# A change to a kernel

A Trainium2 kernel in Tile. Each change is traced through the code before it is run; then its result is given, and at the end why.

## The inputs

From the reference program:

~~~python
D_MODEL = 1024
BATCH = 1
SEQ = 256
DEPTH = 2
HEAD_DIM = 64
EPS = 1e-6
SWA_Q_HEADS = 8
SWA_KV_HEADS = 2
SWA_GROUP = SWA_Q_HEADS // SWA_KV_HEADS
WINDOW = 128
BLOCK = 128
SWA_WIDTH = SWA_Q_HEADS * HEAD_DIM
KV_WIDTH = SWA_KV_HEADS * HEAD_DIM
SSM_WIDTH = D_MODEL // 2
SSM_GROUP_CH = 16
SSM_GROUPS = SSM_WIDTH // SSM_GROUP_CH
SSM_STATE = 64
DT_MIN = 0.001
DT_MAX = 0.1
EVEN_IN = SWA_WIDTH + 2 * KV_WIDTH + SSM_WIDTH
EVEN_MIX = SWA_WIDTH + SSM_WIDTH
SB_HEADS = D_MODEL // HEAD_DIM
SB_WIDTH = SB_HEADS * HEAD_DIM
SB_BLOCK = 128
D_FF = -(-8 * D_MODEL // (3 * 256)) * 256
N_EVEN = (DEPTH + 1) // 2
N_ODD = DEPTH // 2
DEPTH_2 = 1
GLA_HEADS = 4
GLA_DK = 64
GLA_DV = 128
GLA_LOWRANK = 16
GLA_TAU = 16.0
GLA_CHUNK = 64
MOBA_HEADS = 8
MOBA_DH = 64
MOBA_BLOCK = 256
MOBA_TOPK = 3
MOBA_QCHUNK = 128
REL_BUCKETS = 32
REL_MAX_DIST = 128
MEM_LEN = 256
MEM_HEADS = 4
MEM_DH = 128
N_GROUPS = 4
EXPERTS_PER_GROUP = 8
N_EXPERTS = N_GROUPS * EXPERTS_PER_GROUP
def setup_inputs(seed=0):
    out = dict(first_inputs(seed))
    for name, value in second_inputs(seed + 1).items():
        if name != "x":
            out[name + "_2"] = value
    return out
def setup_inputs(seed=0):
    import zlib
    import numpy as np
    out = dict(_drawn_inputs(seed))
    spreads = {}
    factors = {'even_norm': 3.682,
     'q_norm': 5.761,
     'k_norm': 8.0,
     'sinks': 4.31,
     'ssm_a_re': 56.502,
     'ssm_c_im': 2.692,
     'ssm_b_glu': 8.0,
     'odd_norm': 2.729,
     'g_mem_2': 8.0,
     'g_mix_2': 3.109,
     'b_alpha_2': 3.601,
     'g_gla_head_2': 3.69,
     'g_cross_2': 8.0,
     'b_router_group_2': 28.896,
     'b_router_expert_2': 57.288,
     'g_final_2': 8.057,
     'g_moe_2': 8.0,
     'w_router_group_2': 2.77,
     'w_router_expert_2': 2.835}
    for name, (base, spread) in spreads.items():
        noise = np.random.default_rng([zlib.crc32(name.encode()), seed]).standard_normal(out[name].shape)
        drawn = base * np.exp(spread * noise) if base else spread * noise
        out[name] = __import__('jax').numpy.asarray(drawn.astype(out[name].dtype))
    for name, factor in factors.items():
        out[name] = (out[name] * factor).astype(out[name].dtype)
    return out
~~~

## The kernel

This version passes the check below. Parts that the changes do not touch are left out, as marked.

~~~python
import math
from contextlib import ExitStack
import numpy as np
import concourse.bass as bass
import concourse.tile as tile
from concourse import mybir
F32 = mybir.dt.float32
F32R = mybir.dt.float32r
BF16 = mybir.dt.bfloat16
I32 = mybir.dt.int32
AF = mybir.ActivationFunctionType
OP = mybir.AluOpType
AX = mybir.AxisListType
PSUM = bass.MemoryType.PSUM
P = 128
# ... lines 16 to 37 left out
class K:
    def __init__(self, tc, a, out, stop=None):
        self.tc, self.nc, self.a, self.out, self.stop = tc, tc.nc, a, out, stop
        self.ctx = ExitStack()
        self.tg = 0
    def pool(self, name, bufs=1, ctx=None, **kw):
        if kw.get("space") != bass.MemoryType.DRAM:
            kw["reuse_waits"] = "tile"
        return (ctx or self.ctx).enter_context(self.tc.tile_pool(name=name, bufs=bufs, **kw))
    def b8_of(self, pool):
        return lambda: pool.tile([P, 2048], F32, tag="b8", name="b8")
    def b8(self, name, dt=F32):
        self.nt += 1
        t = self.trot[self.nt % len(self.trot)]()
        return t if dt == F32 else t.bitcast(dt)
    def ps(self, name="ps"):
        return self.psum.tile([P, 512], F32, tag="ps", name=name)
    def accs(self, ctx):
        pool = self.pool("acc", 1, ctx, space=PSUM)
        return [[pool.tile([P, 512], F32, name=f"acc{t}{c}") for c in range(2)] for t in range(2)]
    def pa(self, name):
        return self.psa.tile([P, 512], F32, tag="pa", name=name)
    def mm(self, out, lhsT, rhs, start, stop, **kw):
        self.lastmm = self.nc.tensor.matmul(out, lhsT, rhs, start=start, stop=stop, **kw).ins
# ... lines 62 to 69 left out
    def load(self, src):
        n1, n2 = src.shape[1], src.shape[2]
        w = self.wtile(n1, n2)
        with self.after(*self.queue):
            ins = self.nc.sync.dma_start(w, src).ins
        if self.queue:
            self.queue = [ins]
        return w
    def wtile(self, n1, n2):
        self.nw += 1
        return self.wrot[self.nw % len(self.wrot)]().rearrange("p (a b) -> p a b", a=n1)
    def grow(self, name, nw, nh, nt, ctx=None):
        ctx = ctx or self.ctx
        keep = self.wrot, self.hrot, self.trot
        def back():
            self.wrot, self.hrot, self.trot = keep
        ctx.callback(back)
        if nw:
            wpool = self.pool(name + "w", nw, ctx)
            self.wrot, self.nw = [lambda: wpool.tile([P, 2048], F32, tag="w", name="w")] * nw + self.wrot, -1
# ... lines 90 to 92 left out
        if nt:
            self.trot, self.nt = [self.b8_of(self.pool(name + "t", nt, ctx))] * nt + self.trot, -1
    def base(self):
        ctx = ExitStack()
        keep = self.wrot, self.hrot, self.nw, self.nh
        def back():
            self.wrot, self.hrot, self.nw, self.nh = keep
        ctx.callback(back)
        self.wrot, self.hrot, self.nw, self.nh = self.wbase, self.hbase, -1, -1
# ... lines 102 to 105 left out
    def after(self, *ins):
        st = ExitStack()
        for i in ins:
            st.enter_context(self.tc.issue_after(i))
        return st
    def split(self, w):
# ... lines 112 to 115 left out
        with self.after(*self.hold):
            self.last = self.put_split(h, l, w, self.low)
        return h, l
    def load_cols(self, w, c0):
        return self.load(w[:, c0:c0 + 256].rearrange("(k p) n -> p k n", p=P))
    def wcols(self, w, c0):
        t = self.load(w[:, c0:c0 + 256].rearrange("(k p) n -> p k n", p=P))
        return [self.split(t[:, :, f * P:(f + 1) * P]) for f in range(2)]
    def wcolk(self, w, c0):
        t = self.load(w[:, c0:c0 + 256].rearrange("(k p) n -> p k n", p=P))
        return [self.split(t[:, 4 * c:4 * c + 4]) for c in range(2)]
    def wrows(self, w, r0):
        t = self.load(w[r0:r0 + 256, :].rearrange("(k p) n -> p k n", p=P))
        return [self.split(t[:, f:f + 1]) for f in range(2)]
    def wquad(self, w, c0):
        t = self.load(w[:, c0:c0 + 512].rearrange("(k p) n -> p k n", p=P))
# ... lines 132 to 135 left out
    def rsqrt(self, y, v, scale, pool, v2=None):
        V = self.nc.vector
# ... lines 138 to 141 left out
        if v2 is not None:
# ... lines 143 to 146 left out
        V.tensor_scalar(yi, x.bitcast(I32), 1, None, op0=OP.arith_shift_right)
# ... lines 148 to 165 left out
            junk = self.junkp.tile([P, 512], BF16, tag="junk", name="junk")
            self.nc.scalar.activation(junk, xt[:, c * 512:(c + 1) * 512], AF.Square, scale=1.0 / 32,
                                      accum_out=ss[:, c:c + 1])
        r = self.small.tile([P, 1], F32, tag="rstd", name="rstd")
        self.rsqrt(r, ss[:, 0:1], None, self.small, ss[:, 1:2])
        return r
# ... lines 172 to 178 stand in the diff
        for k in ks or range(nk):
            if not isinstance(wp, tuple):
                self.mm(out, wp[:, k, fs], xp[:, k], first and k == 0, k == nk - 1)
                continue
            self.mm3(out, (wp[0][:, k, fs], wp[1][:, k, fs]), (xp[0][:, k], xp[1][:, k]),
                     first and k == 0, k == nk - 1, skip_group_check=ks is not None)
    def gemm_ts(self, ps, halves, xp, cs=(0, 1)):
        for c in cs:
            wp = halves[c]
            for t in range(2):
                tk = slice(t * P, (t + 1) * P)
# ... lines 190 to 197 left out
    def ffn(self, x, i):
        nc, a = self.nc, self.a
        V = nc.vector
        wg, wu, wd = a["ffn_w_gate"][i], a["ffn_w_up"][i], a["ffn_w_down"][i]
        n = DFF // 256
        def gate_up(j):
            ld = [self.load_cols(w, j * 256) for w in (wg, wu)]
            return [[self.split(t[:, :, f * P:(f + 1) * P]) for t in ld] for f in range(2)]
        with self.base():
            w0 = gate_up(0)
        nrm = self.norm = Norm(self, x, a["ffn_norm"][i], "fx")
        xp = nrm.xp
        yield
# ... lines 211 to 216 stand in the diff
                return hq[j], self.wrows(wd, j * 256)
            for j in range(n):
                wp = gate_up(j) if j else w0
                ps = [self.ps("gu") for _ in range(2)]
                for ks in ((range(4), range(4, 8)) if j == 0 else (range(8),)):
                    for f in range(2):
                        for c in range(2):
                            self.gemm_ws(ps[f][:, c * S:(c + 1) * S], wp[f][c], xp, ks=ks, first=c == 0)
                            if j + f + c + ks[0] == 0:
# ... lines 226 to 238 left out
                if 0 < j < n - 1:
                    piece = down(j - 1)
                    for t in range(2):
                        self.accumulate(acc, [piece], t, j == 1, False)
            self.nh = -1
            late = [down(n - 2), down(n - 1)]
            self.finish(x, acc, late, False)
# ... lines 246 to 253 stand in the diff
        for c in cs:
            cols = slice(c * 512, (c + 1) * 512)
            for i, (l, w) in enumerate(k):
                if not isinstance(w, tuple):
                    self.mm(acc[t][c], l[:, ts], w[:, 0, cols], first and i == 0, last and i == len(k) - 1)
                    continue
                (lh, ll), (wh, wl) = l, w
                self.mm3(acc[t][c], (lh[:, ts], ll[:, ts]), (wh[:, 0, cols], wl[:, 0, cols]),
                         first and i == 0, last and i == len(k) - 1)
    def out_proj(self, x, pieces, mp, skew=1, hooks=(), acc=None):
        ctx = ExitStack()
        acc = acc or self.accs(ctx)
        n = len(mp) // 2
        late = []
        for j in range(n):
# ... lines 269 to 271 left out
            if j < n - 1 - skew:
                for t in range(2):
                    self.accumulate(acc, [piece], t, j == 0, False)
            else:
                late.append(piece)
        self.finish(x, acc, late, len(late) == n)
        ctx.close()
    def finish(self, x, acc, late, first):
        self.norm = None
        self.pre_next()
        def done(t, c):
            self.residual(x, acc, t, c)
# ... lines 284 to 287 left out
        for i, piece in enumerate(late):
            self.accumulate(acc, [piece], 0, first and i == 0, i == len(late) - 1)
        self.accumulate(acc, late, 1, first, True, (0,))
# ... lines 291 to 293 left out
        self.accumulate(acc, late, 1, first, True, (1,))
        done(1, 1)
    def even(self, x):
        nc, a = self.nc, self.a
        V = nc.vector
        ctx = ExitStack()
# ... lines 300 to 308 left out
        keep = self.wrot
        h = self.hrot[0]
        s5.bd = [h().bitcast(F32).rearrange("p (s b q) -> p s b q", s=16, b=4) for c in range(2)]
        self.wrot, self.nw = [lambda: h().bitcast(F32)] * 2 + self.wbase, -1
# ... lines 313 to 319 left out
        for f in range(2):
            cs = slice(f * P, (f + 1) * P)
            nc.sync.dma_start(tu[0][:, :, cs], w[:, 768:1024][:, cs].rearrange("(k p) n -> p k n", p=P))
        with self.after(self.made):
# ... lines 324 to 334 left out
        xT = self.xtile("l", "ex").rearrange("p (k n) -> p k n", k=8)
        for j in range(4):
# ... lines 337 to 341 left out
            ks = slice(2 * j, 2 * j + 2)
            if j % 2 == 0:
                turned = V.tensor_tensor(xT[:, ks], pv, gc[:, ks, None].to_broadcast([P, 2, S]), op=OP.mult).ins
            else:
                for i in range(2):
                    nc.scalar.activation(xT[:, 2 * j + i], pv[:, i], AF.Copy, scale=gc[:, 2 * j + i:2 * j + i + 1])
        with self.after(turned):
# ... lines 349 to 352 left out
        for j in range(2):
            for f in range(2):
                self.gemm_ws(pu[j][:, f * S:(f + 1) * S], tu[j], xT, f=f)
            if j == 0:
                with self.after(self.lastmm):
# ... lines 358 to 368 left out
        for j in range(3):
            pq = self.pa("qkv")
            wt = self.load_cols(w, j * 256)
            for t in range(2):
                if 2 * j + t == 3:
                    s5.states_in(0)
                    first = self.lastmm
                for k in range(8):
                    with self.after(*([first] if 2 * j + t >= 3 else [])):
                        self.mm(pq[:, t * 256:(t + 1) * 256], xT[:, k, t * P:(t + 1) * P], wt[:, k], k == 0, k == 7)
# ... lines 379 to 400 left out
        self.wrot, self.nw = self.wbase, -1
        wos = [heads_rows(0)]
        wglu = self.load(a["ssm_w_glu"][0].rearrange("(k p) n -> p k n", p=P))
# ... lines 404 to 407 left out
        with self.after(s5.last):
# ... lines 409 to 445 left out
        self.wrot = keep
        hkeep = self.hrot
        self.hrot, self.nh = [lambda: hp.tile([P, 2048], F32R, tag="wh", name="wh")] * 3 + [lambda: keep[0]().bitcast(F32R)], -1
        self.hold = [s5.last]
        late = [[self.split(wt[:, f:f + 1]) for f in range(2)] for wt in wos[2:]]
        self.hrot, self.hold = hkeep, [nxt]
        self.xgbuf = lambda: self.r8("xg")
# ... lines 453 to 458 stand in the diff
        nc = self.nc
        ss = pool.tile([P, 2, 10], F32, tag="qss", name="qss")
        junk = self.junkp.tile([P, 512], BF16, tag="junk", name="junk").bitcast(F32)
        for sq, hs in ((qT, slice(0, 8)), (junk, slice(8, 10))):
            sq = sq.rearrange("p k n -> p (k n)") if hs.start == 0 else sq
            sq = sq.rearrange("p (t h d) -> p t h d", t=2, d=64)
# ... lines 465 to 474 left out
        for t in range(2):
            ts = slice(t * P, (t + 1) * P)
# ... lines 477 to 484 left out
            for c in range(2):
                pr = slice(64 * c, 64 * c + 64)
                nc.scalar.activation(kT[pr, :, c, ts], pk[pr, 0:256].rearrange("p (k n) -> p k n", k=2), AF.Copy)
    def swa(self, pool, t, qT, kT, v, sink8, rq, mix):
        nc = self.nc
        ts = slice(t * P, (t + 1) * P)
# ... lines 491 to 506 left out
    def soft_exp(self, pool, s, nh, nk, score, bias, scale, sink8, rq=None):
# ... lines 508 to 513 left out
        for h0 in range(0, nh, per):
# ... lines 515 to 517 left out
            if bias is None:
# ... lines 519 to 527 left out
        if rq is not None:
# ... lines 529 to 532 left out
        if sink8 is not None:
# ... lines 534 to 539 left out
        if sink8 is not None:
# ... lines 541 to 546 left out
    def transpose_p(self, pool, dst, s, den, nh, nk):
# ... lines 548 to 550 left out
        for c in range(0, nh, 4):
            hs = slice(c, c + 4)
# ... lines 553 to 561 left out
    def odd(self, x):
        nc, a = self.nc, self.a
        V = nc.vector
# ... lines 565 to 570 left out
        ctx = ExitStack()
# ... lines 572 to 584 left out
        for c in (0, 2, 4, 5):
            cs = slice(c * P, (c + 1) * P)
            nc.gpsimd.affine_select(out=self.sbmask[:, cs], in_=self.sbmask[:, cs], pattern=[[1, P]],
# ... lines 588 to 621 left out
        for i in range(8):
# ... lines 623 to 635 left out
            for c in range(2):
                pr = slice(64 * c, 64 * c + 64)
# ... lines 638 to 645 left out
        self.out_proj(x, lambda j: self.wrows(wo, j * 256), self.ktiles(mix), hooks=hooks,
                      acc=[[self.ps("acc") for _ in range(2)] for _ in range(2)])
        pctx.close()
        ctx.close()
    def stick(self, pp, q, k, v, mix, i):
        nc = self.nc
        V = nc.vector
# ... lines 653 to 664 left out
        V.scalar_tensor_tensor(sp, zv, 0.0, e, op0=OP.max, op1=OP.add)
        for cs, n in ((slice(512, 768), P), (slice(0, 512), S)):
            d = sp[:, cs].rearrange("p (c n) -> p c n", n=n)[:, :, 0:P]
            V.tensor_tensor(d, d, self.before[:, None, :].to_broadcast([P, 2, P]), op=OP.mult)
            split = self.put_split(sh[:, cs], sl[:, cs], sp[:, cs])
        yield
        for s in (sh, sl):
# ... lines 672 to 674 left out
            self.mm(z1, self.ntri, s1, False, s is sl, skip_group_check=True)
        for s in (sh, sl):
            self.mm(z0, self.ntri, s[:, 0:512], False, s is sl, skip_group_check=True)
# ... lines 678 to 680 left out
        ps = z0
        for par in range(2):
            pr = slice(64 * par, 64 * par + 64)
            hs = slice((2 * i + par) * 64, (2 * i + par) * 64 + 64)
# ... lines 685 to 699 left out
        ps = self.pa("bt")
# ... lines 701 to 707 left out
    def mixer(self, x):
        nc, a = self.nc, self.a
        V, G = nc.vector, nc.gpsimd
# ... lines 711 to 716 left out
        ctx = ExitStack()
# ... lines 718 to 751 left out
        for g in range(2):
            pr = slice(64 * g, 64 * g + 64)
            nc.gpsimd.affine_select(out=self.causal64[pr], in_=self.causal64[pr], pattern=[[1, 64]],
                                    compare_op=OP.is_ge, fill=0.0, base=0, channel_multiplier=-1)
        G.tensor_tensor(self.wr, self.wr, self.gcol[:, :, None].to_broadcast([P, 8, 36]), op=OP.mult)
# ... lines 757 to 777 left out
        ps = self.ps("alr")
# ... lines 779 to 783 left out
        ps = self.ps("la")
# ... lines 785 to 788 left out
        for f in range(2):
            fs = slice(f * S, (f + 1) * S)
# ... lines 791 to 795 left out
        V.scalar_tensor_tensor(la, la, 0.0, d1, op0=OP.min, op1=OP.subtract)
        V.tensor_tensor_scan(cum, self.seg, la, 0.0, op0=OP.mult, op1=OP.add)
# ... lines 798 to 810 left out
        q, qs, ks, kl = [qb[:, i] for i in range(4)]
        V.scalar_tensor_tensor(two(q), two(psk[0]), 0.125, Rb, op0=OP.mult, op1=OP.mult)
        V.tensor_tensor(two(kr), two(psk[1]), Rb, op=OP.mult)
        V.tensor_tensor(ks, kr, e2, op=OP.mult)
        V.tensor_tensor(qs, q, e1, op=OP.mult)
        V.tensor_tensor(kl, kr, e3, op=OP.mult)
        V.tensor_tensor(q, q, e4, op=OP.mult)
        og = mp.tile([P, 2, 4, S], F32R, name="og")
        gla = self.gla(mp, q, qs, ks, kl, vg, rg, e4, og)
# ... lines 820 to 857 left out
        for j in range(2):
            tw = [self.load(wpj[c][:, j * 512:(j + 1) * 512].rearrange("(k p) n -> p k n", p=P))
# ... lines 860 to 874 left out
        self.hrot, self.nh = [self.hrot[-1]] * 4 + [lambda v=v: v().bitcast(F32R) for v in self.trot[2:5]], -1
# ... lines 876 to 879 left out
    def moba(self, pool, t, qm, km, vm, bias, om):
        nk = P * (t + 1)
        ts = slice(t * P, (t + 1) * P)
        def score(o, h):
            pr = slice(64 * (h % 2), 64 * (h % 2) + 64)
# ... lines 885 to 888 left out
        ps = self.pa("mo")
# ... lines 890 to 896 left out
    def gla(self, mp, qe, qs, ks, kl, vg, rg, e4, og):
        nc = self.nc
        V = nc.vector
        def tok(t, f, n):
            return slice(f * S + (2 * t + n) * 64, f * S + (2 * t + n) * 64 + 64)
        att = []
        for par in range(2):
            pr = slice(64 * par, 64 * par + 64)
            ps = self.pa(f"ga{par}")
            pv = ps[:, 0:256].rearrange("p (t f c) -> p t f c", t=2, f=2)
            for t in range(2):
                for f in range(2):
                    for n in range(2):
                        sl = tok(t, f, n)
                        self.mm(pv[64 * n:64 * n + 64, t, f], ks[pr, sl], qs[pr, sl], True, True)
# ... lines 912 to 915 left out
        ps = self.pa("klT")
# ... lines 917 to 924 left out
        for n in range(3):
            t, cp = divmod(n, 2)
            cr = slice(64 * cp, 64 * cp + 64)
            for f in range(2):
                for par in range(2):
                    h = 2 * f + par
                    self.mm(pk[cp][64 * par:64 * par + 64, t * 256 + f * P:t * 256 + (f + 1) * P],
# ... lines 932 to 934 left out
        for n in (1, 2):
            t, cp = divmod(n, 2)
            for f in range(2):
                last = f * S + n * 64 + 63
                V.scalar_tensor_tensor(st[:, n, f], st[:, n - 1, f], e4[:, last:last + 1],
                                       pk[cp][:, t * 256 + f * P:t * 256 + (f + 1) * P],
# ... lines 941 to 944 left out
        for t in range(2):
            ps = self.pa("gi")
            for h in range(4):
                for n in range(2):
                    cr = slice(64 * n, 64 * n + 64)
# ... lines 950 to 952 left out
        for par in range(2):
            pr = slice(64 * par, 64 * par + 64)
            ps = self.pa("gx")
            pv = ps.rearrange("p (t f n) -> p t f n", t=2, f=2)
            for n in (1, 2, 3):
                t, cp = divmod(n, 2)
                for f in range(2):
                    self.mm(pv[64 * cp:64 * cp + 64, t, f], qe[pr, f * S + n * 64:f * S + n * 64 + 64],
# ... lines 961 to 971 left out
        for t in range(2):
            hs = slice(4 * t, 4 * t + 4)
# ... lines 974 to 976 left out
        for t in range(2):
# ... lines 978 to 980 left out
            sl = slice(t * P, (t + 1) * P)
            self.put_split(og[:, 0, :, sl], og[:, 1, :, sl], ps.rearrange("p (k n) -> p k n", k=4))
        yield
    def mem_norm(self):
        nc, a = self.nc, self.a
        self.memctx = ExitStack()
        self.early = [self.pool("e0", 1, side="right")]
        mem = self.early[0].tile([P, 2048], F32, tag="w", name="mem").rearrange("p (t n) -> p t n", t=2)
# ... lines 989 to 996 left out
        self.early.append(self.pool("e1", 1, side="right"))
# ... lines 998 to 1008 left out
    def mem(self, x):
        nc, a = self.nc, self.a
        V = nc.vector
# ... lines 1012 to 1021 left out
        ctx = ExitStack()
        self.grow("ch", 0, 4, 0, ctx)
# ... lines 1024 to 1033 left out
        lo = [self.load(wo[j * 256:(j + 1) * 256].rearrange("(k p) n -> p k n", p=P)) for j in range(2)]
# ... lines 1035 to 1074 left out
    def cross(self, pool, b, t, qT, k, v, om):
        ts = slice(t * P, (t + 1) * P)
# ... lines 1077 to 1082 left out
        ps = self.pa("co")
# ... lines 1084 to 1086 left out
        self.put_split(om[:, 0, :, ts], om[:, 1, :, ts], ps.rearrange("p (k n) -> p k n", k=4))
    def moe_loads(self):
        self.early = [lambda v=v: v.tile([P, 2048], F32, tag="w", name="w") for v in self.early] + [self.trot[-1]]
        self.first = []
        for i, w in enumerate(self.early):
            w = w().rearrange("p (k n) -> p k n", k=4)
# ... lines 1093 to 1099 stand in the diff
        V = self.nc.vector
        c = pool.tile([P, 2, n], F32, name="fo_c", tag=f"fo_c{n}")
        o = pool.tile([P, 2, n], F32, name=name)
        V.tensor_tensor_scan(c.rearrange("p t n -> p (t n)"), seg[:, 0:2 * n], ge.rearrange("p t n -> p (t n)"), 0.0,
                             op0=OP.mult, op1=OP.add)
        V.scalar_tensor_tensor(o, c, 1.0, ge, op0=OP.is_equal, op1=OP.mult)
# ... lines 1106 to 1108 left out
        V = nc.vector
# ... lines 1110 to 1118 left out
        V.tensor_reduce(m1, groups(el), axis=AX.X, op=OP.max)
        V.tensor_reduce(gm, gl, axis=AX.X, op=OP.max)
        V.tensor_tensor(groups(e32), groups(el), over(m1, 8), op=OP.is_ge)
        V.tensor_tensor(ge, gl, over(gm, 4), op=OP.is_ge)
# ... lines 1123 to 1125 left out
        V.tensor_reduce(m2, groups(em), axis=AX.X, op=OP.max)
        V.tensor_tensor(groups(o1), groups(o1), over(og, 8), op=OP.mult)
        V.tensor_tensor(groups(e32), groups(em), over(m2, 8), op=OP.is_ge)
        o2 = self.first_of(pool, e32, seg8, 32, "o2")
        V.tensor_tensor(groups(o2), groups(o2), over(og, 8), op=OP.mult)
        A, Wt = pool.tile([P, 2, 32], BF16, name="A"), t2("Wt", 32)
        V.tensor_tensor(A, o1, o2, op=OP.add)
# ... lines 1133 to 1139 left out
        V.tensor_tensor(p2, m2, m1, op=OP.subtract)
        nc.scalar.activation(p2, p2, AF.Exp)
        V.tensor_scalar(d, p2, 1.0, None, op0=OP.add)
        V.reciprocal(d, d)
        V.tensor_tensor(d, d, over(gs, 4), op=OP.mult)
        V.tensor_tensor(p2, d, p2, op=OP.mult)
        V.tensor_tensor(groups(Wt), groups(o1), over(d, 8), op=OP.mult)
        V.tensor_tensor(groups(o2), groups(o2), over(p2, 8), op=OP.mult)
        V.tensor_tensor(Wt, Wt, o2, op=OP.add)
        yield Wt
    def moe(self, x):
# ... lines 1151 to 1156 stand in the diff
        wr, br = self.wr, self.br
        yield
        ctx = ExitStack()
        b = self.wbase[0]
        self.queue = [self.lastdma]
        def w1(i):
            pool = self.pool(f"moew{i}", 1, ctx)
            return lambda: pool.tile([P, 2048], F32, tag="w", name="w")
# ... lines 1165 to 1172 stand in the diff
        seg4 = mp.tile([P, 8], F32)
        seg8 = mp.tile([P, 64], F32)
        for q, n in ((seg4, 4), (seg8, 8)):
            nc.gpsimd.memset(q, 1.0)
            nc.gpsimd.memset(q.rearrange("p (m n) -> p m n", n=n)[:, :, 0:1], 0.0)
        lg = mp.tile([P, 2, 36], F32, name="lg")
        pl = [self.ps("rt") for _ in range(2)]
        for t in range(2):
# ... lines 1181 to 1183 left out
            for k in range(8):
                self.mm(pl[t][:, 0:36], xT[:, k, t * P:(t + 1) * P], wr[:, k], k == 0, k == 7)
        warm = self.ps("warm")
        with self.after(self.lastmm):
# ... lines 1188 to 1193 left out
        ps = self.ps("rk")
        self.mm(ps[:, 0:64], self.before, A.rearrange("p t n -> p (t n)"), True, False)
        self.mm(ps[:, 32:64], self.ones16, A[:, 0], False, True)
        with self.after(self.lastmm):
            self.warm(warm, 5)
        rk = mp.tile([P, 2, 32], F32, name="rk")
# ... lines 1200 to 1206 stand in the diff
        def over(m, p):
            return m[:, :, 4 * p:4 * p + 4, None].to_broadcast([P, 2, 4, CAP])
        def gather(p):
            oh[p] = mp.tile([P, 2, P], F32, tag=f"oh{p % 2}", name="oh")
            V.tensor_tensor(four(oh[p]), io[:, None, None].to_broadcast([P, 2, 4, CAP]), over(rk, p), op=OP.is_equal)
            self.lastoh = V.tensor_tensor(oh[p], oh[p], r[:, :, None].to_broadcast([P, 2, P]), op=OP.mult).ins
            xe = mp.tile([P, 8, P], F32, tag="xe", name="xe")
            yield xe
            n = 4 if p else 2
            for c in range(2):
                for k0 in range(4 * c, 4 * c + 4, n):
                    ps = self.ps("xg")[:, 0:n * P].rearrange("p (k n) -> p k n", k=n)
                    for i in range(n):
# ... lines 1220 to 1226 stand in the diff
            ow = oh.pop(p)
            V.tensor_tensor(four(ow), four(ow), over(Wt, p), op=OP.mult)
            ps = self.ps("owT")
            for t in range(2):
                nc.tensor.transpose(ps[:, t * P:(t + 1) * P], ow[:, t], self.ident)
            ot = mp.tile([P, 2, P], F32, tag="ot", name="ot")
            V.tensor_copy(ot, ps[:, 0:256].rearrange("p (t n) -> p t n", t=2))
            return ot
        def pieces(src):
            return [self.first.pop(0) if self.first else self.load(v) for v in src]
# ... lines 1237 to 1239 left out
        xe = next(nxt)
        next(nxt)
        ri = mp.tile([P, 2], F32, name="ri")
        with self.after(self.lastxe):
# ... lines 1244 to 1247 left out
        for p in range(8):
            last = p == 7
            y = self.gpool.tile([P, 2, 512], F32, tag="gain", name="y")
            hs = []
            for w in (wg, wu):
                ps = self.ps("gu")
                for c in range(2):
                    ch = pieces([self.in_rows(w[4 * p + i], c) for i in range(4)])
                    for k in range(4):
                        for i in range(4):
                            self.mm(ps[CAP * i:CAP * i + CAP, :], part(xe, 4 * c + k, i), ch[i][:, k],
# ... lines 1259 to 1264 stand in the diff
            turn = "s (p k) -> s k p"
            V.tensor_tensor(sk, s.rearrange(turn, k=4), hs[1].rearrange(turn, k=4), op=OP.mult)
            ot = scatter(p)
            if not last:
                nxt = gather(p + 1)
                xe = next(nxt)
                next(nxt)
# ... lines 1272 to 1278 stand in the diff
            ps = self.ps("hT")
            for f in range(4):
                nc.tensor.transpose(ps[:, f * P:(f + 1) * P], sk[:, f], self.ident)
            hT = mp.tile([P, 4, P], F32, tag="hT", name="hT")
            nc.scalar.activation(hT, ps.rearrange("p (f n) -> p f n", f=4), AF.Copy)
            yps = [None, None]
            def down(h, k, ch, kk):
                if yps[h] is None:
                    yps[h] = self.ps("y")
                for i in range(4):
                    self.mm(yps[h][CAP * i:CAP * i + CAP, :], part(hT, k, i), ch[i][:, kk],
                            k == 0, k == 3, tile_position=(0, CAP * i))
            def back(h):
                if h == 0 or last:
# ... lines 1293 to 1300 stand in the diff
                    for h in range(2):
                        down(h, 2 * c + k, [v[:, :, h * 512:(h + 1) * 512] for v in ch], k)
# ... lines 1303 to 1317 stand in the diff
        pctx.close()
        self.spill(x, xo, nrm, r, rk, A, Wr, mp, gf, o)
        ctx.close()
    def final_gain(self):
        nc = self.nc
        w = self.wtile(2, D)
        row = self.a["g_final_2"]
        nc.sync.dma_start(w[0:1, 1], row.rearrange("(o n) -> o n", o=1))
        for c in range(2):
            cs = slice(c * 512, (c + 1) * 512)
            ps = self.ps("gf")
            self.mm(ps, self.ones[0:1], w[0:1, 1, cs], True, True)
            nc.scalar.activation(w[:, 0, cs], ps, AF.Copy)
        return w[:, 0]
# ... lines 1332 to 1334 left out
    def final_second(self, x, g, o, fin):
        nc = self.nc
        V = nc.vector
# ... lines 1338 to 1341 left out
        for t in range(2):
            with self.after(fin.root):
                nc.scalar.activation(o[:, t, 0:512], o[:, t, 0:512], AF.Copy, scale=fin.r[:, t:t + 1])
            nc.sync.dma_start(self.out[0, t * P:(t + 1) * P, :], o[:, t])
    def spill(self, x, xo, nrm, r, rk, A, Wt, mp, gf, o):
        nc, a, tc = self.nc, self.a, self.tc
        V = nc.vector
        ps = self.ps("cnt")
# ... lines 1350 to 1356 left out
        wg, wu, wd = (a[n][0] for n in ("w_exp_gate_2", "w_exp_up_2", "w_exp_down_2"))
        with tc.If(most > CAP):
            with tc.tile_pool(name="spd", bufs=1, space=bass.MemoryType.DRAM) as dp:
# ... lines 1360 to 1364 left out
                xT = self.wtile(8, S)
                for t in range(2):
                    for c in range(2):
# ... lines 1368 to 1371 left out
                        ks = slice(4 * c, 4 * c + 4)
                        V.tensor_tensor(xT[:, ks, t * P:(t + 1) * P], ps.rearrange("p (k n) -> p k n", k=4),
                                        self.gcol[:, ks, None].to_broadcast([P, 4, P]), op=OP.mult)
                hT = self.wtile(8, S)
                hT, up = hT[:, 0:4], hT[:, 4]
                cg = [self.wtile(4, 512) for _ in range(2)]
                cd = [self.wtile(2, D) for _ in range(2)]
                with tc.For_i(0, 32) as e:
                    we = mp.tile([P, 2, 1], F32, name="we")
                    nc.sync.dma_start(we, dw[:, :, bass.ds(e, 1)])
# ... lines 1382 to 1388 stand in the diff
                                self.mm(ps[:, 0:S], cg[k // 4][:, k % 4, f * P:(f + 1) * P], xT[:, k],
                                        k == 0, k == 7)
                            if i == 0:
                                V.tensor_tensor(hT[:, f], ps[:, 0:S], R, op=OP.mult)
                                nc.scalar.activation(hT[:, f], hT[:, f], AF.Silu)
                            else:
                                V.tensor_tensor(up, ps[:, 0:S], R, op=OP.mult)
                                V.tensor_tensor(hT[:, f], hT[:, f], up, op=OP.mult)
                    for c in range(2):
                        nc.sync.dma_start(cd[c], wd[bass.ds(e, 1), c * 256:(c + 1) * 256, :]
                                          .rearrange("o (k p) n -> p (o k) n", p=P))
                    for t in range(2):
                        for c in range(2):
# ... lines 1402 to 1405 left out
                            xs = xo[:, t, c * 512:(c + 1) * 512]
                            V.scalar_tensor_tensor(xs, y, we[:, t], xs, op0=OP.mult, op1=OP.add)
                fin = Norm(self, xo, None, None, (), pool=mp)
                for t in range(2):
                    self.final_first(xo, gf, o, fin, t)
                self.final_second(xo, gf, o, fin)
# ... lines 1412 to 1414 left out
    def consts(self):
        nc = self.nc
        cp = self.cpool
        self.ones = cp.tile([P, P], F32, name="ones")
        nc.vector.memset(self.ones, 1.0)
        self.ident = cp.tile([P, P], F32, name="ident")
# ... lines 1421 to 1423 left out
    def late_consts(self):
        nc = self.nc
        cp = self.pool("late", side="right")
        self.ones16 = cp.tile([P, P], BF16, name="ones16")
        nc.gpsimd.memset(self.ones16, 1.0)
        self.before = cp.tile([P, P], BF16, name="before")
        nc.gpsimd.memset(self.before, 1.0)
        nc.gpsimd.affine_select(out=self.before, in_=self.before, pattern=[[1, P]], compare_op=OP.is_gt,
# ... lines 1432 to 1443 stand in the diff
    def run(self):
        nc, a = self.nc, self.a
        self.cpool = self.pool("const")
        self.small = self.pool("small", 2)
# ... lines 1448 to 1455 stand in the diff
        self.psum = self.pool("psum", 4, space=PSUM)
        x = self.cpool.tile([P, 2, D], F32, name="x")
        self.consts()
        self.nrm, self.nrm2 = [self.pool(name, 1, side="right") for name in ("nrm", "nrm2")]
        stages = [("ffn0", self.ffn(x, 0)), ("odd", self.odd(x)), ("ffn1", self.ffn(x, 1)), ("mixer", self.mixer(x)),
                  ("mem", self.mem(x)),
# ... lines 1462 to 1470 left out
        self.trot = [self.b8_of(self.pool(f"bt{i}", 1, side="right")) for i in range(2)]
        self.xgbuf = self.trot[0]
# ... lines 1473 to 1483 left out
class Norm:
    def __init__(self, k, x, g_row, name, xp=None, g=None, pool=None):
        self.k, self.x, self.pool = k, x, pool or k.nrm
        self.g = k.gain(g_row) if g is None and g_row is not None else g
        self.xp = k.xT_pair(name) if xp is None else xp
        self.xg, self.kept = None, False
        self.r, self.q, self.fast = None, [None, None], False
    def part(self, t, c):
        k = self.k
        cs = slice(c * 512, (c + 1) * 512)
        if self.g is not None:
            if self.xg is None or (t, c) == (1, 1) and not self.kept:
                self.xg = k.xgbuf().rearrange("p (t n) -> p t n", t=2)
            k.nc.vector.tensor_tensor(self.xg[:, t, cs], self.x[:, t, cs], self.g[:, cs], op=OP.mult)
        xg = self.x if self.xg is None else self.xg
        ps = k.ps("psT")
        for i in range(4):
            k.turned = k.nc.tensor.transpose(ps[:, i * P:(i + 1) * P], xg[:, t, (4 * c + i) * P:(4 * c + i + 1) * P], k.ident).ins
        sl = (slice(None), slice(4 * c, 4 * c + 4), slice(t * P, (t + 1) * P))
# ... lines 1503 to 1505 left out
        else:
            ins = k.put_split(self.xp[0][sl], self.xp[1][sl], pv)
            if self.pool is k.nrm:
# ... lines 1509 to 1513 left out
        V = nc.vector
# ... lines 1515 to 1524 left out
    def rms_part(self, t, c):
        k, nc, pool = self.k, self.k.nc, self.pool
        V = nc.vector
        if self.r is None:
# ... lines 1529 to 1540 left out
        V.tensor_scalar(u, y, y, v, op0=OP.mult, op1=OP.mult)
# ... lines 1542 to 1544 left out
        V = nc.vector
# ... lines 1546 to 1548 left out
        ps = k.ps("R")
# ... lines 1550 to 1556 left out
class S5:
# ... lines 1558 to 1569 left out
    def zeros(self):
# ... lines 1571 to 1576 left out
        KT = k.xtile("h", "KT")
# ... lines 1578 to 1604 left out
        V = self.nc.vector
# ... lines 1606 to 1616 left out
        V = nc.vector
# ... lines 1618 to 1620 left out
        ps = k.pa("s5p")
# ... lines 1622 to 1628 left out
        V.tensor_tensor(th, ai, dt, op=OP.mult)
        V.tensor_tensor(adt, ar, dt, op=OP.mult)
# ... lines 1631 to 1658 left out
        V.tensor_tensor(t1, t1, t2, op=OP.add)
# ... lines 1660 to 1668 left out
        V.tensor_tensor(self.mag4, mag, mag, op=OP.mult)
        V.tensor_tensor(self.mag4, self.mag4, self.mag4, op=OP.mult)
# ... lines 1671 to 1676 left out
    def inputs(self):
        nc, bn, bd = self.nc, self.bn, self.bd
        V = nc.vector
# ... lines 1680 to 1682 left out
        for p in range(4):
# ... lines 1684 to 1687 left out
            for g in range(2):
                pr = slice(64 * g, 64 * g + 64)
# ... lines 1690 to 1707 left out
        V = nc.vector
# ... lines 1709 to 1724 left out
        k, V = self.k, self.nc.vector
# ... lines 1726 to 1728 left out
    def factors(self):
        nc, k, sp = self.nc, self.k, self.sp
        self.cd = cd = sp.tile([P, 2, 16, 16], F32, name="cd")
        for c in range(2):
# ... lines 1733 to 1737 left out
            for g in range(2):
                pr = slice(64 * g, 64 * g + 64)
                nc.scalar.activation(cd[pr, c].rearrange("p (j t) q -> p j t q", j=4), pv[pr, g], AF.Copy,
                                     scale=1.0 - 2.0 * c)
        ps = k.pa("s5d")
# ... lines 1743 to 1745 left out
    def outputs(self):
        nc, k = self.nc, self.k
        V = nc.vector
# ... lines 1749 to 1751 left out
        for i in range(5):
# ... lines 1753 to 1756 left out
            for g in range(2):
                pr = slice(64 * g, 64 * g + 64)
                qs = slice(16 * g, 16 * g + 16)
                V.tensor_tensor(Q[pr, :, :, i, qs], v1[pr], v2[pr], op=OP.add)
    def direct(self):
        nc, k, Q, KT = self.nc, self.k, self.Q, self.KT
        for s4 in range(4):
# ... lines 1764 to 1771 left out
            ss = slice(4 * s4, 4 * s4 + 4)
            for b in range(4):
                pr = slice(32 * b, 32 * b + 32)
                nc.scalar.activation(KT[pr, ss, b:4], pk[pr, :, b:4], AF.Copy)
    def shuffle(self, uT):
        k, V = self.k, self.nc.vector
# ... lines 1778 to 1798 left out
    def scan(self, j):
        nc, k = self.nc, self.k
        V = nc.vector
# ... lines 1802 to 1815 left out
        self.last = V.tensor_tensor(Gs[:, 1], A[:, 1, 1], A[:, 0, 0], op=OP.add).ins
# ... lines 1817 to 1831 left out
    def gate(self, wglu, bglu, mix):
        nc, k = self.nc, self.k
        V = nc.vector
# ... lines 1835 to 1852 left out
        for f in range(4):
# ... lines 1854 to 1858 left out
            last = k.put_split(mix[:, 0, f].rearrange("p (a b) -> p b a", b=4),
                               mix[:, 1, f].rearrange("p (a b) -> p b a", b=4), sg.rearrange("p (b a) -> p b a", b=4))
        return last[0]
_INS = ["x", "even_norm", "even_w_in", "q_norm", "k_norm", "sinks", "ssm_a_re", "ssm_a_im", "ssm_b_re",
# ... lines 1863 to 1865 left out
        "w_proj_gla_2", "w_proj_moba_2", "w_out_2", "g_cross_2", "w_cq_2", "w_ckv_2", "w_co_2", "g_moe_2",
        "w_router_group_2", "b_router_group_2", "w_router_expert_2", "b_router_expert_2", "w_exp_gate_2",
# ... lines 1868 to 1887 left out
~~~

## The check

Each version is built for the chip and then run in the instruction-level simulator with its race detector on. The run must end, and the outputs must be finite and agree with the reference within bounds. A version can fail by a data race, a semaphore race, a deadlock, NaN or inf, wrong values, a read of memory that it has not written, or a refusal by the build. The simulator fills memory that was never written with NaN and refuses most reads of bytes that still belong to an earlier tile. Tile gives a tile its slot at its first write; tiles of one tag take their slots in the order in which the code first writes them, while other ready work may be reordered; a deadlock over slots is found when the kernel is built.

## Change 1, to the kernel above

~~~diff
--- before.py
+++ after.py
@@ -172,7 +172,7 @@
     def xT_pair(self, name):
         return tuple(self.xtile(c, name + c, F32R).rearrange("p (k n) -> p k n", k=8) for c in "hl")
     def xtile(self, c, name, dt=F32):
-        t = self.xpool.tile([P, 2080], F32, tag="xT" + c, name=name)[:, 16:2064]
+        t = self.xpool.tile([P, 2048], F32, tag="xT" + c, name=name)
         return t if dt == F32 else t.bitcast(dt)
     def gemm_ws(self, out, wp, xp, nk=8, f=0, ks=None, first=True, M=P):
         fs = slice(f * P, f * P + M)
@@ -211,6 +211,7 @@
         with ExitStack() as ctx:
             acc = self.accs(ctx)
             self.grow(f"f{i}", 3, 5, 0, ctx)
+            self.gap(448, ctx)
             hp = self.pool(f"ffn{i}", 5, ctx)
             hq = [[] for _ in range(n)]
             def down(j):
@@ -246,8 +247,12 @@
     def ktiles(self, m):
         return [(m[0][:, k], m[1][:, k]) for k in range(m[0].shape[1])]
     def residual(self, x, acc, t, c):
-        xs = x[:, t, c * 512:(c + 1) * 512]
-        self.nc.vector.tensor_tensor(xs, xs, acc[t][c], op=OP.add)
+        xs, a = x[:, t, c * 512:(c + 1) * 512], acc[t][c]
+        o = xs
+        if self.turned_x is not None:
+            o = self.turned_x[:, t, c * 512:(c + 1) * 512].rearrange("p (k q) -> p k q", k=4)
+            xs, a = [v.rearrange("p (q k) -> p k q", k=4) for v in (xs, a)]
+        self.nc.vector.tensor_tensor(o, xs, a, op=OP.add)
     def accumulate(self, acc, pieces, t, first, last, cs=(0, 1)):
         ts = slice(t * P, (t + 1) * P)
         k = [(lhs[f], wp[f]) for lhs, wp in pieces for f in range(len(lhs))]
@@ -453,6 +458,8 @@
         self.out_proj(x, lambda j: late[j - 2] if j > 1 else [wos[j][:, f:f + 1] for f in range(2)],
                       [mixa[:, k] for k in range(4)] + [(mixb[:, 0, k], mixb[:, 1, k]) for k in range(4)])
         ctx.close()
+    def gap(self, n, ctx=None):
+        self.pool("gap", 1, ctx).tile([P, n // 4], F32, name="gap")
     def r8(self, name):
         return self.rot.tile([P, 2048], F32, tag="r8", name=name)
     def qk_norm(self, pool, qk, qg, qT, kT, rq):
@@ -1093,7 +1100,7 @@
             self.nc.sync.dma_start(w, self.in_rows(self.a["w_exp_gate_2"][0][i], 0))
             self.first.append(w)
     def in_rows(self, w, c):
-        return w.rearrange("(p c k) n -> c p k n", c=2, k=4)[c]
+        return w[512 * c:512 * c + 512].rearrange("(p k) n -> p k n", k=4)
     def out_rows(self, w, c):
         return w.rearrange("(p c k) n -> c p k n", c=2, k=2)[c]
     def first_of(self, pool, ge, seg, n, name):
@@ -1151,6 +1158,8 @@
         nc, a = self.nc, self.a
         V = nc.vector
         wg, wu, wd = (a[n][0] for n in ("w_exp_gate_2", "w_exp_up_2", "w_exp_down_2"))
+        x0 = x.rearrange("p t n -> p (t n)")
+        self.turned_x = x = self.xtile("l", "x").rearrange("p (t n) -> p t n", t=2)
         xT = self.xtile("h", "rT").rearrange("p (k n) -> p k n", k=8)
         nrm = self.norm = Norm(self, x, None, None, [xT])
         nrm.fast = True
@@ -1165,8 +1174,8 @@
         mw = [w1(i) for i in range(9)]
         mp = self.pool("moe", 1, ctx)
         hb = [lambda: self.hbpool.tile([P, 2048], F32, tag="wh", name="w")] * 2
-        self.wrot = (self.early + self.trot[:1] + [b, lambda: self.xtile("l", "w"), b, b, lambda: self.xtile("h", "w")]
-                     + hb + mw[4:5] + hb + [mw[i] for i in (8, 7, 0, 3, 2, 1, 5, 6)])
+        self.wrot = (self.early + self.trot[:1] + [b, b, b] + hb + mw[4:5] + hb
+                     + [mw[i] for i in (8, 7, 0, 3, 2, 1, 5, 6)] + [lambda: x0, lambda: self.xtile("h", "w")])
         self.nw = 2
         io = mp.tile([P, CAP], F32)
         nc.gpsimd.iota(io, pattern=[[1, CAP]], base=1, channel_multiplier=0, allow_small_or_imprecise_dtypes=True)
@@ -1200,7 +1209,7 @@
         V.scalar_tensor_tensor(rk, ps[:, 0:64].rearrange("p (t n) -> p t n", t=2), 1.0, A, op0=OP.add, op1=OP.mult)
         pctx = ExitStack()
         acc = self.accs(pctx)
-        xk = x.rearrange("s t (p k) -> s t k p", k=8)
+        xk = x.rearrange("p t (k n) -> p t k n", k=8)
         oh = {}
         def four(m):
             return m.rearrange("p t (i n) -> p t i n", i=4)
@@ -1220,7 +1229,7 @@
                         for t in range(2):
                             self.mm(ps[:, i], xk[:, t, k0 + i], oh[p][:, t], t == 0, t == 1)
                     ks = slice(k0, k0 + n)
-                    self.lastxe = V.tensor_tensor(xe[:, ks], ps, self.gcol8[:, ks, None].to_broadcast([P, n, P]),
+                    self.lastxe = V.tensor_tensor(xe[:, ks], ps, self.gcol[:, ks, None].to_broadcast([P, n, P]),
                                                   op=OP.mult).ins
                 yield
         def scatter(p):
@@ -1259,6 +1268,8 @@
                                     c == 0 and k == 0, c == 1 and k == 3, tile_position=(0, CAP * i))
                     next(nxt, None)
                 hs.append(ps)
+                if last and w is wg:
+                    gf = self.final_gain()
             s = y[:, 0]
             nc.scalar.activation(s, hs[0], AF.Silu)
             sk = y[:, 1].rearrange("s (k p) -> s k p", k=4)
@@ -1272,7 +1283,6 @@
                 next(nxt)
             else:
                 self.tc.keep_in_program_order(nc.scalar.preload_act_table_set("sqrt_and_others"))
-                gf = self.final_gain()
                 o = self.wtile(2, D)
                 xo = self.wtile(2, D)
                 fin = Norm(self, xo, None, None, (), pool=mp)
@@ -1293,8 +1303,8 @@
                     nc.scalar.activation(y[:, h], yps[h], AF.Copy)
                 else:
                     V.tensor_copy(y[:, h], yps[h])
-                for t in range(2):
-                    self.mm(acc[t][h], ot[:, t], y[:, h], p == 0, last)
+            def put(h, t):
+                self.mm(acc[t][h], ot[:, t], y[:, h], p == 0, last)
             for c in range(1 if last else 2):
                 ch = pieces([self.out_rows(wd[4 * p + i], c) for i in range(4)])
                 for k in range(2):
@@ -1303,15 +1313,27 @@
             if not last:
                 for h in range(2):
                     back(h)
+                    for t in range(2):
+                        put(h, t)
                 continue
             for h in range(2):
                 cs = slice(h * 512, (h + 1) * 512)
-                for k in range(2, 4):
-                    ch = self.load(wd[4 * p:4 * p + 4, :, cs].rearrange("i (p k) n -> k p i n", k=4)[k])
-                    down(h, k, [ch[:, i:i + 1] for i in range(4)], 0)
+                ch = [self.load(wd[4 * p:4 * p + 4, :, cs].rearrange("i (p k) n -> k p i n", k=4)[k])
+                      for k in range(2, 4)]
+                for k in range(2):
+                    down(h, k + 2, [ch[k][:, i:i + 1] for i in range(4)], 0)
+                    if h:
+                        with self.after(self.lastmm):
+                            put(0, k)
                 back(h)
+            for h in range(2):
+                cs = slice(h * 512, (h + 1) * 512)
                 for t in range(2):
-                    V.tensor_tensor(xo[:, t, cs], x[:, t, cs], acc[t][h], op=OP.add)
+                    if h:
+                        put(h, t)
+                    V.tensor_tensor(xo[:, t, cs].rearrange("p (q k) -> p q k", k=4),
+                                    x[:, t, cs].rearrange("p (k q) -> p q k", k=4),
+                                    acc[t][h].rearrange("p (q k) -> p q k", k=4), op=OP.add)
                     if h == 0:
                         self.final_first(xo, gf, o, fin, t)
             self.final_second(xo, gf, o, fin)
@@ -1382,7 +1404,7 @@
                     for i, w in enumerate((wg, wu)):
                         for c in range(2):
                             nc.sync.dma_start(cg[c], w[bass.ds(e, 1), c * 512:(c + 1) * 512, :]
-                                              .rearrange("o (k p) n -> p (o k) n", p=P))
+                                              .rearrange("o (p k) n -> p (o k) n", k=4))
                         for f in range(4):
                             ps = self.ps("spg")
                             for k in range(8):
@@ -1432,12 +1454,13 @@
                                 fill=0.0, base=0, channel_multiplier=-1)
         a = self.a
         self.wr = cp.tile([P, 8, 36], F32, name="wr")
-        nc.gpsimd.dma_start(self.wr[:, :, 0:4], a["w_router_group_2"][0].rearrange("(k p) n -> p k n", p=P))
-        nc.gpsimd.dma_start(self.wr[:, :, 4:36], a["w_router_expert_2"][0].rearrange("(k p) n -> p k n", p=P))
+        for c in range(2):
+            nc.gpsimd.dma_start(self.wr[:, 4 * c:4 * c + 4, 0:4], self.in_rows(a["w_router_group_2"][0], c))
+        for c in range(2):
+            nc.gpsimd.dma_start(self.wr[:, 4 * c:4 * c + 4, 4:36], self.in_rows(a["w_router_expert_2"][0], c))
         self.gcol = cp.tile([P, 8], F32, name="gcol")
-        nc.gpsimd.dma_start(self.gcol, a["g_moe_2"][0].rearrange("(k p) -> p k", p=P))
-        self.gcol8 = cp.tile([P, 8], F32, name="gcol8")
-        nc.gpsimd.dma_start(self.gcol8, a["g_moe_2"][0].rearrange("(p k) -> p k", k=8))
+        nc.gpsimd.dma_start(self.gcol.rearrange("p (c k) -> p c k", c=2),
+                            a["g_moe_2"][0].rearrange("(c p k) -> p c k", c=2, k=4))
         self.br = cp.tile([P, 36], F32, name="br")
         nc.gpsimd.dma_start(self.br[:, 0:4], self.bcast_row(a["b_router_group_2"][0], 4))
         nc.gpsimd.dma_start(self.br[:, 4:36], self.bcast_row(a["b_router_expert_2"][0], 32))
@@ -1448,8 +1471,10 @@
         self.gpool = self.pool("gain", 1)
         self.junkp = self.pool("junk", 1)
         self.xpool = self.pool("xT", 1)
+        self.gap(320)
         self.nw = self.nh = self.nt = 0
         self.hold, self.low, self.queue = [], None, []
+        self.turned_x = None
         self.wrot, self.hrot, self.trot = [], [], []
         self.grow("a", 3, 4, 0)
         self.wbase, self.hbase, self.hbpool = self.wrot, self.hrot, self.hpool
~~~

### Trace

1. Hunks in order.
- H1 `xtile`: tags `xTh`/`xTl` shrink from 2080 to 2048 fp32 columns, the 16-column offset goes.
- H2 `ffn`: `self.gap(448, ctx)`, an unwritten SBUF tile.
- H3 `residual`: with `turned_x` set, writes a permuted sum into `turned_x` instead of `x`.
- H4 `gap`: new pool "gap", tile `[P, n // 4]`.
- H5 `in_rows`: new row map per half `c`.
- H6 `moe` head: `x0` is the old `x`; `x` becomes a tile of tag `xTl`.
- H7 `wrot`: reordered, loses the `xTl` entry, gains `x0`.
- H8 `xk`: contiguous k blocks.
- H9 gather scale: `gcol8` to `gcol`.
- H10, H11 `final_gain()` moves ahead of the last up-projection loads.
- H12, H13 `put` split from `back`; last-trip order; `xo` unpermuted.
- H14 spill weight rows.
- H15 `wr`, `gcol` loads; `gcol8` removed.
- H16 `self.gap(320)`, `self.turned_x = None`.

2. Layout (H3, H5, H8, H9, H14, H15). `o` is viewed "p (k q) -> p k q" and `xs`, `a` "p (q k) -> p k q", k=4. So turned column 512c+128k+q holds original column 512c+4q+k. Block K=4c+k of `xk`, position q, is feature 512c+4q+k. `in_rows(w, c)` gives `[p, k]` = row 512c+4p+k: equal. `gcol[p, 4c+k]` from "(c p k) -> p c k" is g[512c+4p+k]; `wr[:, 4c+k]` uses `in_rows`; spill's "o (p k) n" with k=4 on rows c*512.. gives the same row. `Norm.part` transposes `xg[:, t, (4*c+i)*P:...]` of the turned tile, so `xT[:, K]` agrees with `wr[:, K]`. Sample: c=1, k=2, p=5 gives 534 in all five places. Consistent.

3. Unpermute (H13). `x[:, t, cs]` as "(k q) -> q k" reads column 128k+q = original 4q+k; `xo` and `acc` as "(q k) -> q k" address 4q+k. Matching; one PSUM input only, on VectorE, legal. In H3 likewise one PSUM input, strides inside the row.

4. Who writes the new `x` before it is read? The `moe` head runs up to its `yield`, sets `turned_x`; `finish` calls `pre_next()` and then `done(t, c)` calls `self.residual` for all (t, c), covering the four 512-column quarters. Is an earlier residual diverted? The stage list puts `mem` last before the left-out tail, and `self.norm = Norm(...)` in the head shows that the head runs inside the preceding stage's `finish`, so only `mem`'s residual sees it. Lines 284-287, 291-293 and 1462-1470 are left out. The earlier `xTl` tile belongs to a norm whose readers are projections that precede `mem`'s output projection; the slot frees without a cycle.

5. Ring, by index (21 entries): 0-2 early (e0, e1, `trot[-1]`), 3 `trot[0]`, 4-6 b, 7-8 hb, 9 mw4, 10-11 hb, 12-19 mw, 20... Recount: 3+1+3+2+1+2+8+2 = 22. So 12-19 mw, 20 is `x0`, 21 is `xTh`. The old ring: 3+1+5+2+1+2+8 = 22, same length. The `xTl` entry had to leave since `x` holds that one slot through the `xo` adds and the spill; it did.

6. Load numbering. Each trip has 8 gate, 8 up, 8 down loads = 24. `first` supplies loads 0-2 at slots 0-2; with `nw = 2`, load n uses index n mod 22. p=0: loads 0-23; load 20 overwrites `x0`, load 21 takes `xTh`. p=3: loads 72-95, indices 6..21, 0..7. Each group of four is consumed before its slot returns 22 loads later; b has 3 slots, hb 4 entries, 4 slots by `grow("a", 3, 4, 0)`.

7. Is `x0` dead at load 20? Its last printed readers are `mem`'s residual adds; Tile orders the DMA write after them as accesses to one tile, and later reuse after the matmul reads. In `moe`, `x` is rebound, so `xk`, the `xo` add and `self.spill(x, ...)` all get the turned tile. `Norm` was built on the turned tile too. `moe` is the stage that writes `self.out`; no printed line reads the old `x` later. Load 21 waits for `rT`'s release after the router matmuls, issued long before.

8. Last trip, p=7: starts at load 168, index 14. Gate 168-175 use 14..21. `gf` = 176, index 0 (e0). Up 177-184 use 1..8. `o` = 185, index 9 (mw4); `xo` = 186, index 10 (hb). Down c=0: 187-190, indices 11-14. h=0: 191, 192 (15, 16); h=1: 193, 194 (17, 18).

9. Spill: `xT` 195 index 19; `hT` 196 index 20 (`x0`); `cg` 197, 198 indices 21 (`xTh`), 0 (e0). Index 0 is `gf`'s slot: is `gf` still live? `self.early` entries 0 and 1 are `v.tile([P, 2048], F32, tag="w", name="w")` on pools `self.pool("e0", 1, side="right")`, one buffer. `gf` is passed to `spill` and read at the end of the `If`: `self.final_first(xo, gf, o, fin, t)`. `cg[1]` is first written in `For_i` by `nc.sync.dma_start(cg[c], ...)`, and needs the e0 slot, released only after that `final_first`, which depends on `xo`, which depends on matmuls reading `cg[1]`. That is a cycle.

10. Cross-check with the old code. There up loads were 176-183, `gf` 184 (index 8), `o` 185, `xo` 186, downs 187-194, spill 195-200: indices 19, 20, 21, 0, 1, 2. `gf` at 8 was clear of these six, so the numbering fits a passing version, while the new order moves `gf` to index 0, hit by load 198. Could the offset be wrong? Lines 1237-1239, 1244-1247 and 1360-1364 are left out. Any extra `wtile` before `gf` shifts both equally; the distance from `gf` to `cg[1]` is 8 up + 2 + 4 + 4 + xT, hT, cg0, cg1 = 22 allocations, exactly the ring length. Even a shift of a few in the spill keeps `gf` within the six spill tiles, at distances 19..24. The `If` body is scheduled at build time whether or not `most > CAP` at run time, so the cycle exists in the built program.

11. PSUM order (H12, H13). `put(0, k)` runs during h=1, after `back(0)` wrote `y[:, 0]`; `put(1, t)` follows `back(1)`. Each `acc[t][h]` gets one matmul per trip, start at p=0, stop at p=7, in its own bank. `final_first` under h==0 is unchanged in what precedes it for tile t. In `final_gain`, `ps("gf")` now lives beside `hs[0]` and one gather-free trip: at most `hs[0]`, two gf tiles, `hs[1]` in 4 slots; fine.

12. Gaps and space (H1, H2, H4, H16). `xpool` saves 2×128 bytes, `gcol8` 32; gaps add 320 and 448 bytes per partition. The total cannot be formed. Whether a never-written tile, or a pool name "gap" repeated while the first such pool is still open, is accepted is not shown; the Trainium skill does not say.

13. Weighing. The layout closes in steps 2-3, `x0` reuse in step 7. The found fault is the slot cycle of steps 9-10: `cg[1]` needs the single e0 slot held by `gf`, whose last read follows the loop using `cg[1]`. It is independent of schedule and data and is met at build, ahead of any run-time fault. A refusal from the gaps is only possible. Forecast: deadlock over slots, found at build.

Verdict before the run: it deadlocks (chance of passing: 17 in 100).

### Result

The version deadlocked.

~~~text
DeadlockException: Deadlock detected!
Tile w_10909 (needed by I-10912, BassTileLoopBlock from kernel.py::1401) is waiting for a slot of tag 'w' (without tag= or offset=, a tile's tag is its name) of pool 'e0' (bufs=1); all of that tag's slots are held by w_10676.
If the tiles on a line above must be live at the same time, raise bufs= for their tag or give some of them another tag.
  line 1909, in kernel: with tile.TileContext(nc) as tc:
~~~

## Trying a fix

Steps 9 and 10 found it: w_10909 fits `cg[1]`, needed by loop block I-10912, and w_10676 fits `gf` in the one-buffer pool e0, 22 allocations earlier. A repair must carry the spill past index 0 and keep `gf` early; advancing `self.nw` before `cg` does both.

~~~diff
--- before.py
+++ after.py
@@ -1397,4 +1397,5 @@
                 hT = self.wtile(8, S)
                 hT, up = hT[:, 0:4], hT[:, 4]
+                self.nw += 2
                 cg = [self.wtile(4, 512) for _ in range(2)]
                 cd = [self.wtile(2, D) for _ in range(2)]
~~~

Indices 21 and 0 are skipped: `cg` takes 1 and 2, `cd` takes 3 and 4. Their last loads are up-projection weights 177 to 180, released before the spill; `gf`, `o` and `xo` stay at 0, 9 and 10. No memory is added. A left-out reader of `trot[0]`, or a data fault behind the refused build, remains possible, but the deadlock should be gone. Chance of passing: 77 in 100.

The patched version passed the check.

The pass confirms that skipping two ring entries before `cg` removes the slot cycle; the patched version was not run on a chip. It cures the fault, keeps `gf` early, and leaves the `xTh` and e0 entries unused by the spill, with `cd` moved to indices 3 and 4. "A repair must carry the spill past index 0" is too strong: moving `gf` to an index clear of the spill would also serve. "Fits" rests on left-out spill lines.

## Why change 1 failed

A tile in a one-buffer pool keeps its slot until its last use, so the first write of whatever is allocated one ring length later has to come after that use. The rule is Tile's slot allocation over the ring that `wtile` walks. Before the change, `gf` was allocation 184, index 8, clear of the spill's indices 19, 20, 21, 0, 1, 2.

On a chip. The build stops while the instructions are being ordered, so no program exists and nothing reaches a chip.

The trace in hindsight. The verdict was right. Steps 9 and 10 decided it, using the numbering of steps 6 and 8, which recounts correctly.

Step 5 opened with "21 entries"; the ring has 22, as the step itself corrected.

Step 11 called the last trip gather-free. It is: both halves of `gather(7)` run at the end of the trip before, and the first `next(nxt, None)` of the last trip only ends the generator. So the verdict does not change.

Step 4 rested on left-out lines for when `turned_x` is set. Steps 6 and 10 rested on left-out lines for the `hb` slot count and for further `wtile` calls.

The patched version keeps both `gap` calls, so the doubt of step 12 is settled: the build accepts them. It also keeps the layout and the `x0` reuse, which pass in the simulator. No message shows whether the spill branch executed.

To carry over. When an allocation is moved within a round-robin ring whose pools have no more slots than ring entries, recompute its index and those of the allocations it passes. Check that no later allocation that must take its slot (one ring length later where the pool has one slot and one ring entry, as e0 here), including those in conditional or loop blocks, is needed before the moved tile's last use, and do the same for the allocations it passes.
